# A change to a kernel

A Trainium2 kernel in Tile for eight cores. Each change is traced through the code before it is run; then its result is given, and at the end why.

## The inputs

From the reference program:

~~~python
D_MODEL = 2048
BATCH = 1
SEQ = 256
DEPTH = 1
D_MIX = D_MODEL
CONV_WIDTH = D_MIX // 4
CONV_GROUPS = 4
CONV_GROUP_DIM = CONV_WIDTH // CONV_GROUPS
CONV_K = 3
ATTN_HEAD_DIM = 64
ATTN_HEADS = (D_MIX // 4) // ATTN_HEAD_DIM
ATTN_KV_HEADS = 2
ATTN_WIDTH = ATTN_HEADS * ATTN_HEAD_DIM
ATTN_KV_WIDTH = ATTN_KV_HEADS * ATTN_HEAD_DIM
WINDOW = 128
ATTN_BLOCK = 128
GDN_HEAD_DIM = 128
GDN_WIDTH = D_MIX - CONV_WIDTH - ATTN_WIDTH
GDN_HEADS = GDN_WIDTH // GDN_HEAD_DIM
GDN_CONV_K = 4
GDN_CHUNK = 64
D_FF = 4 * D_MODEL
EPS = 1e-6
IN_SPLITS = (CONV_WIDTH, CONV_WIDTH, CONV_WIDTH,
             ATTN_WIDTH, ATTN_KV_WIDTH, ATTN_KV_WIDTH,
             GDN_WIDTH, GDN_WIDTH, GDN_WIDTH, GDN_WIDTH,
             GDN_HEADS, GDN_HEADS)
D_IN = sum(IN_SPLITS)
kernel_name = "hybrid_parallel_heads_conv_swa_gdn"
_drawn_inputs = setup_float32
def setup_float32(seed: int = 0) -> dict:
    key = jax.random.key(0)
    ks = jax.random.split(key, 18)
    f32 = jnp.float32
    def nrm(k, shape, scale):
        return jax.random.normal(k, shape, f32) * scale
    def gain(k, shape):
        return 1.0 + 0.05 * jax.random.normal(k, shape, f32)
    dt = jnp.exp(jax.random.uniform(ks[12], (DEPTH, GDN_HEADS), f32, math.log(1e-3), math.log(1e-1)))
    return {
        "x": nrm(ks[0], (BATCH, SEQ, D_MODEL), 1.0),
        "norm1_g": gain(ks[1], (DEPTH, D_MODEL)),
        "w_in": nrm(ks[2], (DEPTH, D_MODEL, D_IN), D_MODEL ** -0.5),
        "conv_w": nrm(ks[3], (DEPTH, CONV_K, CONV_WIDTH), CONV_K ** -0.5),
        "conv_out_g": gain(ks[4], (DEPTH, CONV_WIDTH)),
        "q_norm_g": gain(ks[5], (DEPTH, ATTN_HEAD_DIM)),
        "k_norm_g": gain(ks[6], (DEPTH, ATTN_HEAD_DIM)),
        "attn_sinks": nrm(ks[7], (DEPTH, ATTN_HEADS), 1.0),
        "attn_out_g": gain(ks[8], (DEPTH, ATTN_WIDTH)),
        "gdn_conv_w": nrm(ks[9], (DEPTH, GDN_CONV_K, 3 * GDN_WIDTH), GDN_CONV_K ** -0.5),
        "gdn_A_log": jnp.log(jax.random.uniform(ks[10], (DEPTH, GDN_HEADS), f32, 1.0, 16.0)),
        "gdn_dt_bias": dt + jnp.log(-jnp.expm1(-dt)),
        "gdn_norm_g": gain(ks[11], (DEPTH, GDN_HEAD_DIM)),
        "w_out": nrm(ks[13], (DEPTH, D_MIX, D_MODEL), D_MIX ** -0.5),
        "norm2_g": gain(ks[14], (DEPTH, D_MODEL)),
        "w_up": nrm(ks[15], (DEPTH, D_MODEL, D_FF), D_MODEL ** -0.5),
        "w_down": nrm(ks[16], (DEPTH, D_FF, D_MODEL), D_FF ** -0.5),
    }
def setup_float32(seed=0):
    import zlib
    import numpy as np
    out = dict(_drawn_inputs(seed))
    spreads = {}
    factors = {'conv_out_g': 2.78, 'attn_sinks': 64.0, 'attn_out_g': 2.87, 'gdn_norm_g': 2.981}
    for name, (base, spread) in spreads.items():
        noise = np.random.default_rng([zlib.crc32(name.encode()), seed]).standard_normal(out[name].shape)
        drawn = base * np.exp(spread * noise) if base else spread * noise
        out[name] = __import__('jax').numpy.asarray(drawn.astype(out[name].dtype))
    for name, factor in factors.items():
        out[name] = (out[name] * factor).astype(out[name].dtype)
    return out
def setup_inputs():
    return {k: jnp.asarray(v).astype(jnp.bfloat16) for k, v in setup_float32(0).items()}
~~~

## The kernel

This version passes the check below. Parts that the changes do not touch are left out, as marked.

~~~python
import concourse.bass as bass
from concourse import mybir
from concourse.replica_groups import get_hbm_peer
dt = mybir.dt
BF, F32, I32 = dt.bfloat16, dt.float32, dt.int32
ALU = mybir.AluOpType
AF = mybir.ActivationFunctionType
CORES = ("core_a", "core_b", "hbm")
BLOCKS = ("hbm", "core_a", "core_b")
GROUPS = [list(range(8))]
POOL = [mybir.EngineType.Pool]
EPS = 1e-6
# ... lines 13 to 28 left out
def kernel(tc, ins, outs):
# ... lines 30 to 35 left out
    V, A, G, T = nc.vector, nc.scalar, nc.gpsimd, nc.tensor
    with tc.sbuf_pool(name="sb", bufs=1) as sb, tc.psum_pool(name="ps", bufs=1) as ps:
        def pt_(tag, bufs, shape, d):
            return ps.tile(list(shape), d, name=tag, tag=tag, bufs=bufs)
        def acc(shape=(128, 512), d=F32):
            return pt_("acc", 3, shape, d)
        def at(shape=(128, 512), d=F32):
            return pt_("at", 2, shape, d)
        def cv(shape=(128, 512), d=F32):
            return pt_("cv", 1, shape, d)
# ... lines 46 to 48 left out
        def anyb(shape=(128, 512), d=F32):
            rot[0] += 1
            return (acc, acc, lambda *z: iv(0, *z), lambda *z: iv(1, *z))[rot[0] % 4](shape, d)
        cnt = [0]
        def S(shape, d=BF, name=None, tag=None, bufs=None):
            cnt[0] += 1
            nm = f"{name or 't'}{cnt[0]}"
            return sb.tile(list(shape), d, name=nm, tag=tag or nm, bufs=bufs or 1)
# ... lines 57 to 92 left out
        def wtile(nm, shape):
            wt[nm] = S(shape, BF, f"w{nm}", "w4", 8)
            return wt[nm]
        def big(nm, off, halves=2):
            t = wtile(nm, (128, 8, 256))
            for h in range(halves):
                n = 8 // halves
# ... lines 100 to 109 left out
        t = wtile("akcc", (128, 8, 2, 2, 64))
        seg(t, 0, 2048, 64, kv, 64)
        seg(t, 1, 512, 128, pr_sp, 128)
        t = wtile("aqcb", (128, 8, 2, 2, 64))
        seg(t, 0, 1536, 128, pr_sp, 128)
        seg(t, 1, 0, 128, pr_sp, 128)
        t = wtile("avcx", (128, 8, 2, 2, 64))
# ... lines 117 to 153 left out
        ident = S((128, 128), BF, "ident")
        G.memset(ident[:], 0.0)
        G.affine_select(out=ident[:], in_=ident[:], compare_op=ALU.not_equal,
# ... lines 157 to 161 left out
        xp = {}
        for nm in ("k", "v", "q", "yc"):
            xp[nm] = S((128, 260), BF, f"xp{nm}")
            G.memset(xp[nm][:, 0:4], 0.0)
# ... lines 166 to 179 left out
        ones_f = S((128, 128), F32, "onesf")
        V.memset(ones_f[:], 1.0)
        ones_b = S((128, 128), BF, "onesb")
        V.memset(ones_b[:], 1.0)
# ... lines 184 to 190 left out
        def heat(n, prev=None):
            for _ in range(n):
# ... lines 193 to 197 left out
        pg1 = at((128, 64), BF)
        T.transpose(pg1[:, 0:8], g1n[:], ident[0:8, 0:8])
# ... lines 200 to 203 left out
        for i in range(2):
            for k4 in range(4):
                k = 4 * i + k4
                pt = (acc, at, acc, cv)[k4]((128, 256), BF)
                for h in range(2):
                    lasttr = T.transpose(pt[:, 128 * h : 128 * h + 128],
                                xn[i][:, h, 128 * k4 : 128 * k4 + 128], ident[:])
                lastx = V.tensor_scalar(xT[:, k, :], pt[:], g1[:, k : k + 1], None, ALU.mult)
            for h in range(2):
                lastsq = A.activation(junk[:], xn[i][:, h, :], AF.Square, accum_out=ssq[:, h, i : i + 1])
# ... lines 214 to 216 left out
        sq_i = V.tensor_reduce(sq_[:], ssq[:], mybir.AxisListType.X, ALU.add)
        after(sq_i, lastx)
        P = S((128, 7, 2, 256), BF, "P", "P8")
        R = S((128, 7, 256), BF, "R")
        names = ["k", "v", "akcc", "aqcb", "avcx", "q", "z"]
        def exchange(pairs, stream):
            outs_ = [o for o, _ in pairs]
            with tc.collective(replica_groups=GROUPS, shared_outs=outs_, sems=len(outs_), stream=stream,
                               alternate_barrier_sems=True) as cc:
                for arm in tc.SwitchCoreId(POOL):
                    peer = get_hbm_peer(arm.pa)
                    for n, (o, src) in enumerate(pairs):
                        cc.remote_dma(o, src(1 - arm.logical % 2), remote_sem=cc.sems[n], pid=peer.peer_pid,
                                      routing_id=peer.peer_routing_id, dma_engine_mask=peer.peer_dma_mask)
                    inc = bin(peer.peer_dma_mask).count("1")
                for n, o in enumerate(outs_):
                    cc.wait_inc(cc.sems[n], inc, acquire=[o])
        def halves(nms):
            return [(R[:, names.index(n), :], lambda u, n=n: P[:, names.index(n), u, :]) for n in nms]
        exchange([(sqr[:], lambda u: sq_[:])], "x0")
        def lhs(nm, u, k):
            w = wt[nm]
# ... lines 239 to 241 left out
        def rsq(o, i, scale, lo=0, ec=0):
            A.activation(o, i, AF.Ln, scale=scale, bias=epsc[lo : lo + i.shape[0], ec : ec + 1])
            A.activation(o, o, AF.Exp, scale=-0.5)
        def sigm(t, y):
            A.activation(t, y, AF.Relu, bias=epsc[:, 2:3])
            A.activation(t, t, AF.Exp, scale=-1.0, bias=epsc[:, 2:3])
            A.activation(t, t, AF.Ln, bias=1.0)
            A.activation(t, t, AF.Exp, scale=-1.0)
        with tc.manual_schedule(engines={mybir.EngineType.PE, mybir.EngineType.Activation, mybir.EngineType.DVE}):
            def allgather(dst, src, stream=None, pat="R p f -> S p R f"):
                with tc.collective(replica_groups=GROUPS, shared_outs=[dst], sems=1, stream=stream) as cc:
                    (recv,) = cc.sems
                    inc = cc.remote_dma_broadcast_einops(dst, src, remote_sem=recv, repeat=pat)
                    cc.wait_inc(recv, inc, acquire=[dst])
            def go(gen, n=1):
                for _ in range(n):
                    next(gen, None)
            pps = {}
            def part(nm):
                ps_ = pps[nm] = [acc((128, 256)) for _ in range(2)]
                if nm in ("akcc", "aqcb", "avcx"):
                    order = [(u, k) for u in range(2) for k in range(8)]
                else:
                    order = [(u, 4 * h + k) for h in range(2) for u in range(2) for k in range(4)]
                for u, k in order:
                    T.matmul(ps_[u][:], lhsT=lhs(nm, u, k), rhs=xT[:, k, :], start=k == 0, stop=k == 7)
                    yield
            def dup(nm):
                return A.copy(wt[nm][:, :, 1, 0, :], wt[nm][:, :, 0, 0, :])
            def evac(nm, u, scaled=True):
                o = P[:, names.index(nm), u, :]
                if scaled:
                    V.tensor_tensor(o, pps[nm][u][:], rB[:], ALU.mult)
                else:
                    (V.tensor_copy if nm == "k" and u == 0 else A.copy)(o, pps[nm][u][:])
            def own(nm):
                return P[:, names.index(nm), bass.ds(par_dve, 1), :].rearrange("p o t -> p (o t)")
            def got(nm):
                return R[:, names.index(nm), :]
            ident_f = V.tensor_copy(identf[:], ident[:])
            triu = S((128, 128), F32, "triu")
            V.tensor_tensor(triu[:], jj[:], ii[:], ALU.is_le)
            gt = S((128, 128), F32, "gt")
            V.tensor_tensor(gt[:], jj[:], ii[:], ALU.is_gt)
            utb = S((128, 128), F32, "utb")
            V.tensor_tensor(utb[:], jj[:], ii[:], ALU.is_lt)
            xx = S((128, 128), I32, "xx")
            V.tensor_tensor(xx[:], ii[:], jj[:], ALU.bitwise_xor)
            xf = S((128, 128), F32, "xf")
            V.tensor_copy(xf[:], xx[:])
            xl = S((128, 128), I32, "xl")
            V.tensor_scalar(xl[:], xf[:].bitcast(I32), 23, None, ALU.logical_shift_right)
            xg = S((128, 128), F32, "xg")
            V.tensor_tensor(xg[:], xl[:], gt[:], ALU.mult)
            go(part("k"), 17)
            evac("k", 0, False)
            evac("k", 1, False)
            pg = at((128, 2, 16))
            for h in range(2):
                for k in range(8):
                    T.matmul(pg[:, h, :], lhsT=xT[:, k, 128 * h : 128 * h + 128], rhs=wgb[:, k, :],
                             start=k == 0, stop=k == 7)
            sp_ = S((128, 32), F32, "sp")
            sr_ = S((128, 32), F32, "sr")
            V.tensor_copy(sp_[:], pg[:].rearrange("p h c -> p (h c)"))
            exchange(halves(["k"]) + [(sr_[:], lambda u: sp_[:])], "x1")
            ss = S((128, 2), F32, "ss")
# ... lines 309 to 315 stand in the diff
            for h in range(2):
                V.tensor_scalar(dg[:, h, :], identf[:], r1[:, h : h + 1], None, ALU.mult)
# ... lines 318 to 324 stand in the diff
            V.tensor_copy(PT[:], pp[:, :])
            bs = at((128, 8))
# ... lines 327 to 333 stand in the diff
            def tapA(j):
                A.activation(cwd[j][:], ident[:], AF.Identity, scale=PT[:, 16 + j : 17 + j])
            for j in range(4, 7):
                tapV(j)
            tapA(7)
            dup("akcc")
            evac("v", 0, False)
            evac("v", 1, False)
            exchange(halves(["v"]), "x2")
            def conv(nm, tap0, pool_):
                pc = pool_((128, 256))
                for j in range(4):
                    T.matmul(pc[:], lhsT=cwd[tap0 + j][:], rhs=xp[nm][:, 1 + j : 257 + j], start=j == 0, stop=j == 3)
                return pc
            def sigm_(t, y):
                A.activation(t, y, AF.Relu, bias=epsc[:, 2:3])
                yield
                A.activation(t, t, AF.Exp, scale=-1.0, bias=epsc[:, 2:3])
                yield
                A.activation(t, t, AF.Ln, bias=1.0)
                yield
                A.activation(t, t, AF.Exp, scale=-1.0)
                yield
            tk = S((128, 256), F32, "ttk")
            V.tensor_tensor(tk[:], own("k"), got("k"), ALU.add)
            V.tensor_tensor(xp["k"][:, 4:260], tk[:], rB[:], ALU.mult)
            sA = S((128, 32), F32, "sA")
            V.tensor_tensor(sA[:], sp_[:], sr_[:], ALU.add)
            pak = part("akcc")
            go(pak, 5)
            pc = conv("k", 4, cv)
            thk = S((128, 256), F32, "thk", "th", 2)
            sink, alog, dtb = sc[:, 0:1], sc[:, 1:2], sc[:, 2:3]
            ea = S((128, 1), F32, "ea")
            A.activation(ea[:], alog, AF.Exp)
            ba = S((128, 2, 2), F32, "ba")
            pgv = sA[:].rearrange("p (h c) -> p h c", h=2)
            for kd in (1, 0):
                V.tensor_tensor(ba[:, kd, :], pgv[:, :, bass.ds(pid_dve + 8 * kd, 1)].rearrange("p h o -> p (h o)"),
                                r1[:], ALU.mult)
            zz = S((128, 2), F32, "zz")
# ... lines 375 to 428 stand in the diff
            V.reciprocal(ne[:], kss[:])
            V.tensor_tensor(ne[:], ne[:], nbeta[:], ALU.mult)
            NT = S((128, 2, 128), BF, "NT")
# ... lines 432 to 443 stand in the diff
            A.activation(rk[:], lnk[:], AF.Exp, scale=-0.5)
# ... lines 445 to 458 stand in the diff
                                  mybir.DependencyInfo(mybir.DependencyClass.Sync, mybir.DependencyReason.DATA), reason="late")
# ... lines 460 to 465 stand in the diff
                o = 0 if l % 2 == 0 else 384
                for h in range(2):
                    T.matmul(pw[h][:, o : o + 128], lhsT=NT[:, h, :], rhs=X[h], start=True, stop=True)
                    Wt[h] = S((128, 128), BF, f"W{l}{h}", f"W{h}", 3)
                    V.tensor_tensor(Wt[h][:], pw[h][:, o : o + 128], lmask[l][:], ALU.mult)
                    yield
                for h in range(2):
                    at_[h] = S((128, 256), BF, f"X{l}{h}", f"X{h}", 3)
                    if 0 < l < 6:
                        T.matmul(pw[h][:, 128:256], lhsT=XT[h], rhs=Wt[h][:], start=True, stop=True)
                    T.matmul(pw[h][:, 256:384], lhsT=Wt[h][:], rhs=XT[h], start=True, stop=True)
                    if 0 < l < 6:
                        A.copy(at_[h][:, 0:128], pw[h][:, 128:256])
                        X[h] = at_[h][:, 0:128]
                    else:
                        X[h] = Wt[h][:]
                    yield
                for h in range(2):
                    (V.tensor_copy if l == 6 and h == 0 else A.copy)(at_[h][:, 128:256], pw[h][:, 256:384])
                    XT[h] = at_[h][:, 128:256]
                yield
            v2 = S((128, 256), BF, "s2v")
            q2 = S((128, 256), BF, "s2q")
            kd0 = S((128, 128), BF, "kd0")
            kb1 = S((128, 128), BF, "kb1")
# ... lines 491 to 636 stand in the diff
                T.matmul(pS[b][:, n - 128 : n], lhsT=aq[:, 128 * b : 128 * b + 128], rhs=akn[:, n - 128 : n],
                         start=False, stop=True)
# ... lines 639 to 644 stand in the diff
            T.matmul(pwT[:], lhsT=kb1[:], rhs=XT[1], start=True, stop=True)
# ... lines 646 to 738 stand in the diff
            qe1 = S((128, 128), BF, "qe1")
            pq = cv((128, 256))
            qkT = S((128, 256), BF, "qkT")
            po0 = iv(0, (128, 128))
            po1 = iv(1, (128, 128))
            for h in range(2):
                sl = slice(128 * h, 128 * h + 128)
                T.matmul(pq[:, sl], lhsT=kT[:, sl], rhs=q2[:, sl], start=True, stop=True)
                V.scalar_tensor_tensor(qkT[:, sl], pq[:, sl], rk[:, h : h + 1], Dq[:, h, :], ALU.mult, ALU.mult)
                if h == 0:
                    T.matmul(po0[:], lhsT=vn0[:], rhs=qkT[:, 0:128], start=True, stop=True)
            V.tensor_tensor(qe1[:], q2[:, 128:256], egB1, ALU.mult)
            T.matmul(po1[:], lhsT=S1[:], rhs=qe1[:], start=True, stop=False)
            T.matmul(po1[:], lhsT=vn1[:], rhs=qkT[:, 128:256], start=False, stop=True)
            sqq = S((128, 256), BF, "sqq")
            A.activation(sqq[:], q2[:], AF.Square, scale=1.024)
            V.scalar_tensor_tensor(zg[:], zr[:], PT[:, 28:29], zt[:], ALU.mult, ALU.mult)
            M2 = [S((128, 128), BF, "M2") for _ in range(2)]
            ev2 = [S((128, 8, 128), BF, "ev2") for _ in range(2)]
            def gdn_out(po_, h):
                sl = slice(128 * h, 128 * h + 128)
                sq = S((128, 128), BF, f"osq{h}")
                A.activation(sq[:], po_[:], AF.Square)
                og = S((128, 128), F32, f"og{h}")
                V.tensor_tensor(og[:], po_[:], zg[:, sl], ALU.mult)
                pn = (cv, at)[h]((128, 128))
                T.matmul(pn[:], lhsT=c64[:], rhs=sqq[:, sl], start=True, stop=False)
                T.matmul(pn[:], lhsT=ones_b[:], rhs=sq[:], start=False, stop=True)
                rr = S((128, 128), F32, f"orr{h}")
                rsq(rr[:], pn[:], 1.0 / 128, 0, 1)
                V.tensor_tensor(M2[h][:], og[:], rr[:], ALU.mult)
                allgather(ev2[h][:], M2[h][:], stream=f"m{h}")
            gdn_out(po0, 0)
            gdn_out(po1, 1)
            pxo = at((128, 2, 256), BF)
            for j in range(2):
                for h in range(2):
                    T.transpose(pxo[:, j, 128 * h : 128 * h + 128], xo[:, h, 128 * j : 128 * j + 128], ident[:])
            xoT = S((128, 2, 256), F32, "xoT")
            A.copy(xoT[:], pxo[:])
            for j in range(2):
                p = acc((128, 256))
                for r in range(8):
                    T.matmul(p[:], lhsT=wo1[:, r, 128 * j : 128 * j + 128], rhs=ev1[:, r, :], start=r == 0, stop=r == 7)
                V.tensor_tensor(xoT[:, j, :], p[:], xoT[:, j, :], ALU.add)
        x1T = S((128, 2, 256), F32, "x1T")
        hm = [S((128, 2, 128), BF, "hm") for _ in range(2)]
        hall = [S((128, 8, 2, 128), BF, "hall") for _ in range(2)]
        s1q = S((128, 2, 256), BF, "s1q")
        for h in range(2):
            sl = slice(128 * h, 128 * h + 128)
            for j in range(2):
                p = acc((128, 128))
                for r in range(8):
                    T.matmul(p[:], lhsT=wo2[:, r, 128 * j : 128 * j + 128], rhs=ev2[h][:, r, :], start=r == 0, stop=r == 7)
                V.tensor_tensor(x1T[:, j, sl], p[:], xoT[:, j, sl], ALU.add)
                V.tensor_scalar(hm[h][:, j, :], x1T[:, j, sl], PT[:, 36 + j : 37 + j], None, ALU.mult)
            allgather(hall[h][:].rearrange("p r j t -> p r (j t)"), hm[h][:].rearrange("p j t -> p (j t)"), stream=f"h{h}")
        for j in range(2):
            A.activation(s1q[:, j, :], x1T[:, j, :], AF.Square)
        pss = at((128, 2))
        for h in range(2):
            for j in range(2):
                T.matmul(pss[:, h : h + 1], lhsT=s1q[:, j, 128 * h : 128 * h + 128], rhs=ones_b[:, 0:1],
# ... lines 803 to 806 left out
        allgather(ssa[:], ssm[:], stream="s")
        r2 = S((128, 2), F32, "r2")
        V.tensor_reduce(r2[:], ssa[:].rearrange("p r h -> p h r"), mybir.AxisListType.X, ALU.add)
        V.tensor_scalar(r2[:], r2[:], 1.0 / 2048, EPS, ALU.mult, ALU.add)
        V.reciprocal(r2[:], r2[:])
        px1 = at((128, 2, 256))
# ... lines 813 to 816 left out
        A.copy(x1n[:], px1[:])
        hg = [[None, None], [None, None]]
        for h in range(2):
            for gi in range(2):
# ... lines 821 to 830 left out
                t = S((128, 8, 512), BF, f"hg{h}{gi}", ("P8", "xx8", "csa", None)[2 * h + gi])
                allgather(t[:], hid[:].rearrange("p f t -> p (f t)"), stream=f"d{h}{gi}")
                hg[h][gi] = t
        def finish(p, h, c0, w):
            fin = S((128, w), BF, f"fin{h}{c0}")
            V.scalar_tensor_tensor(fin[:], p, r2[:, h : h + 1], x1n[:, h, c0 : c0 + w], ALU.mult, ALU.add)
            full = S((128, 8, w), BF, f"full{h}{c0}", None)
            allgather(full[:], fin[:], stream=f"q{h}{c0}")
# ... lines 839 to 852 left out
~~~

## The check

Each version is built for the chip and then run in the instruction-level simulator with its race detector on. The run must end, and the outputs must be finite and agree with the reference within bounds. A version can fail by a data race, a semaphore race, a deadlock, NaN or inf, wrong values, a read of memory that it has not written, or a refusal by the build. The simulator fills memory that was never written with NaN and refuses most reads of bytes that still belong to an earlier tile. Tile gives a tile its slot at its first write; tiles of one tag take their slots in the order in which the code first writes them, while other ready work may be reordered; a deadlock over slots is found when the kernel is built.

## Change 1, to the kernel above

~~~diff
--- before.py
+++ after.py
@@ -309,7 +309,13 @@
             V.tensor_tensor(ss[:], sq_[:], sqr[:], ALU.add)
             r1 = S((128, 2), F32, "r1")
             rsq(r1[:], ss[:], 1.0 / 2048)
+            lmask = [S((128, 128), BF, f"lm{l}") for l in range(7)]
+            def mklm(l):
+                V.scalar_tensor_tensor(lmask[l][:], xg[:], float(127 + l), ident[:], ALU.is_equal, ALU.max)
             dg = S((128, 2, 128), F32, "r1d")
+            mklm(0)
+            mklm(1)
+            mklm(2)
             rBp = at((128, 256))
             pv_ = part("v")
             go(pv_, 8)
@@ -318,7 +324,8 @@
                 T.matmul(rBp[:, 128 * h : 128 * h + 128], lhsT=ones_f[:], rhs=dg[:, h, :], start=True, stop=True)
             rB = S((128, 256), F32, "rB")
             A.copy(rB[:], rBp[:])
-            go(pv_, 4)
+            for l in range(3, 6):
+                mklm(l)
             pp = cv((128, 64), BF)
             T.transpose(pp[:, :], par[:], ident[0:64, 0:64])
             PT = S((128, 64), F32, "PT")
@@ -327,7 +334,7 @@
             T.matmul(bs[:, 0:8], lhsT=ones_b[0:1, :], rhs=small[:], start=True, stop=True)
             sc = S((128, 8), F32, "sc")
             V.tensor_copy(sc[:], bs[:, 0:8])
-            go(pv_, 5)
+            go(pv_, 9)
             cwd = [S((128, 128), BF, f"cwd{j}") for j in range(12)]
             def tapV(j):
                 V.tensor_scalar(cwd[j][:], ident[:], PT[:, 16 + j : 17 + j], None, ALU.mult)
@@ -375,54 +382,59 @@
             V.tensor_scalar(zz[:], ba[:, 1, :], dtb, None, ALU.add)
             beta = S((128, 2), F32, "beta")
             V.tensor_scalar(beta[:], ba[:, 0, :], -44.0, None, ALU.max)
+            for j in range(8, 12):
+                tapV(j)
+            mklm(6)
+            sgk = sigm_(thk[:], pc[:])
             az = S((128, 2), F32, "az")
+            lnz = S((128, 2), F32, "lnz")
             A.activation(az[:], zz[:], AF.Abs)
+            go(sgk)
             A.activation(az[:], az[:], AF.Exp, scale=-1.0)
-            lnz = S((128, 2), F32, "lnz")
+            go(sgk)
             A.activation(lnz[:], az[:], AF.Ln, bias=1.0)
             A.activation(beta[:], beta[:], AF.Exp, scale=-1.0)
-            lmask = [S((128, 128), BF, f"lm{l}") for l in range(7)]
-            def mklm(l):
-                V.scalar_tensor_tensor(lmask[l][:], xg[:], float(127 + l), ident[:], ALU.is_equal, ALU.max)
+            go(sgk, 3)
             gl = S((128, 2), F32, "gl")
             V.scalar_tensor_tensor(gl[:], zz[:], 0.0, lnz[:], ALU.max, ALU.add)
             V.tensor_scalar(gl[:], gl[:], ea[:, 0:1], -1.0, ALU.mult, ALU.mult)
             gtri = S((128, 2, 128), F32, "gtri")
             for h in range(2):
                 V.tensor_scalar(gtri[:, h, :], triu[:], gl[:, h : h + 1], None, ALU.mult)
+            go(pak, 12)
+            tv = S((128, 256), F32, "ttv")
+            V.tensor_tensor(tv[:], own("v"), got("v"), ALU.add)
+            V.tensor_tensor(xp["v"][:, 4:260], tv[:], rB[:], ALU.mult)
+            p1 = at((128, 256))
+            for h in range(2):
+                T.matmul(p1[:, 128 * h : 128 * h + 128], lhsT=gt[:], rhs=gtri[:, h, :], start=True, stop=True)
+            kT = S((128, 256), BF, "kT")
+            V.tensor_tensor(kT[:], pc[:], thk[:], ALU.mult)
+            paq = part("aqcb")
+            go(paq, 2)
+            sqk = S((128, 256), BF, "sqk")
+            A.activation(sqk[:], kT[:], AF.Square)
+            dT = S((128, 2, 128), F32, "dT")
+            A.activation(dT[:].rearrange("p a b -> p (a b)"), p1[:], AF.Exp)
             V.tensor_scalar(beta[:], beta[:], 1.0, None, ALU.add)
             V.reciprocal(beta[:], beta[:])
             nbeta = S((128, 2), F32, "nbeta")
             V.tensor_scalar(nbeta[:], beta[:], -1.0, None, ALU.mult)
-            sgk = sigm_(thk[:], pc[:])
-            go(sgk, 5)
-            go(pak, 12)
-            evac("akcc", 0)
-            mklm(0)
-            mklm(1)
-            p1 = at((128, 256))
-            for h in range(2):
-                T.matmul(p1[:, 128 * h : 128 * h + 128], lhsT=gt[:], rhs=gtri[:, h, :], start=True, stop=True)
-            paq = part("aqcb")
-            go(paq, 2)
-            evac("akcc", 1)
-            kT = S((128, 256), BF, "kT")
-            V.tensor_tensor(kT[:], pc[:], thk[:], ALU.mult)
-            dT = S((128, 2, 128), F32, "dT")
-            sqk = S((128, 256), BF, "sqk")
-            A.activation(dT[:].rearrange("p a b -> p (a b)"), p1[:], AF.Exp)
-            A.activation(sqk[:], kT[:], AF.Square)
             gp = iv(0, (128, 2, 128))
             for h in range(2):
                 T.matmul(gp[:, h, :], lhsT=kT[:, 128 * h : 128 * h + 128],
                          rhs=kT[:, 128 * h : 128 * h + 128], start=True, stop=True)
             DTs = S((128, 2, 128), F32, "DTs")
+            evac("akcc", 0)
             for h in range(2):
                 V.tensor_tensor(DTs[:, h, :], dT[:, h, :], utb[:], ALU.mult)
-            go(paq, 2)
             pk2 = iv(1, (128, 2))
             for h in range(2):
                 T.matmul(pk2[:, h : h + 1], lhsT=sqk[:, 128 * h : 128 * h + 128], rhs=ones_b[:, 0:1], start=True, stop=True)
+            pcv = conv("v", 8, at)
+            go(paq, 14)
+            thv = S((128, 256), F32, "thv", "th", 2)
+            sgv = sigm_(thv[:], pcv[:])
             kss = S((128, 2), F32, "kss")
             kssi = V.tensor_scalar(kss[:], pk2[:], EPS, None, ALU.add)
             ne = S((128, 2), F32, "ne")
@@ -432,12 +444,7 @@
             for h in range(2):
                 V.scalar_tensor_tensor(NT[:, h, :], gp[:, h, :], ne[:, h : h + 1], DTs[:, h, :], ALU.mult, ALU.mult)
                 V.tensor_tensor(NT[:, h, :], NT[:, h, :], ident[:], ALU.add)
-            p3 = at((128, 256))
-            T.matmul(p3[:, 0:128], lhsT=ones_f[:], rhs=gtri[:, 1, :], start=True, stop=True)
-            T.matmul(p3[:, 128:129], lhsT=triu[:], rhs=gl[:, 1:2], start=True, stop=True)
-            T.matmul(p3[:, 129:130], lhsT=gt[:], rhs=gl[:, 0:1], start=True, stop=True)
-            T.matmul(p3[:, 130:131], lhsT=ones_f[:], rhs=gl[:, 1:2], start=True, stop=True)
-            eg = S((128, 131), F32, "eg")
+            evac("akcc", 1)
             lnk = S((128, 2), F32, "lnk")
             A.activation(lnk[:], kss[:], AF.Ln)
             rk = S((128, 2), F32, "rk")
@@ -445,14 +452,14 @@
             sk = S((128, 2), F32, "sk")
             A.activation(sk[:], lnk[:], AF.Exp, scale=0.5)
             dup("avcx")
+            go(sgv, 3)
+            eg = S((128, 131), F32, "eg")
             egB1, egc1, ekd0 = eg[:, 0:128], eg[:, 128:129], eg[:, 129:130]
             ctap = [S((128, 64), BF, f"ctap{j}") for j in range(3)]
             for j in range(3):
                 gi_ = G.tensor_scalar(ctap[j][64:128, :], ident[64:128, 64:128], PT[64:128, 32 + j : 33 + j], None, ALU.mult)
                 tc.add_manual_dep(gi_.ins, kssi.ins.name,
                                   mybir.DependencyInfo(mybir.DependencyClass.Sync, mybir.DependencyReason.DATA), reason="late")
-            for j in range(8, 12):
-                tapV(j)
             for j in range(4):
                 gi_ = G.tensor_scalar(cwd[j][:], ident[:], PT[:, 16 + j : 17 + j], None, ALU.mult)
                 tc.add_manual_dep(gi_.ins, kssi.ins.name,
@@ -460,6 +467,11 @@
             X = [ident[:], ident[:]]
             XT = [ident[:], ident[:]]
             pw = [iv(h, (128, 512)) for h in range(2)]
+            NEG = -1.0e30
+            mcur = S((128, 128), BF, "mcur")
+            mprev = S((128, 128), BF, "mprev")
+            V.tensor_scalar(mcur[:], utb[:], NEG, None, ALU.mult)
+            V.tensor_scalar(mprev[:], utb[:], 1.0, -NEG, ALU.subtract, ALU.mult)
             Wt = [None, None]
             at_ = [None, None]
             def inv(l):
@@ -491,146 +503,114 @@
             E = {nm: S((128, 256), BF, f"E{nm}") for nm in ("akcc", "aqcb", "avcx")}
             hi = slice(64, 128)
             yc = xp["yc"]
+            p3 = at((128, 256))
+            kds = S((128, 2), F32, "kds")
+            pav = part("avcx")
             lv = inv(0)
             go(lv)
-            go(paq, 2)
-            go(lv)
-            go(paq, 4)
+            go(pav, 2)
+            go(lv)
+            go(pav, 2)
             evac("aqcb", 0)
-            kds = S((128, 2), F32, "kds")
-            go(lv)
-            go(paq, 2)
-            go(lv)
-            go(paq, 5)
-            go(lv)
-            A.activation(eg[:], p3[:, 0:131], AF.Exp)
-            mklm(2)
+            go(lv)
+            go(pav, 2)
+            go(lv)
+            go(pav, 2)
+            go(lv)
+            go(sgv)
             evac("aqcb", 1)
-            pav = part("avcx")
             lv = inv(1)
             go(lv)
+            go(pav, 2)
+            go(lv)
+            go(pav, 2)
+            V.tensor_tensor(v2[:], pcv[:], thv[:], ALU.mult)
+            go(lv)
+            go(pav, 2)
+            go(lv)
             go(pav, 3)
             go(lv)
-            go(pav, 3)
-            tv = S((128, 256), F32, "ttv")
-            V.tensor_tensor(tv[:], own("v"), got("v"), ALU.add)
-            go(lv)
-            go(pav, 3)
-            go(lv)
-            go(lv)
-            V.tensor_tensor(kds[:, 0:1], rk[:, 0:1], ekd0, ALU.mult)
-            V.tensor_scalar(kds[:, 1:2], egc1, -1.0, None, ALU.mult)
-            V.tensor_tensor(xp["v"][:, 4:260], tv[:], rB[:], ALU.mult)
-            mklm(3)
-            pk = at((128, 256), BF)
-            for h in range(2):
-                T.transpose(pk[:, 128 * h : 128 * h + 128], kT[:, 128 * h : 128 * h + 128], ident[:])
-            go(pav, 3)
-            A.activation(kd0[:], pk[:, 0:128], AF.Identity, scale=kds[:, 0:1])
-            A.activation(kb1[:], pk[:, 128:256], AF.Identity, scale=kds[:, 1:2])
+            evac("avcx", 0)
+            pq_ = part("q")
             lv = inv(2)
             go(lv)
-            go(pav, 5)
-            go(lv)
-            mklm(4)
-            evac("avcx", 0)
-            pcv = conv("v", 8, cv)
-            thv = S((128, 256), F32, "thv", "th", 2)
-            sgv = sigm_(thv[:], pcv[:])
-            go(lv)
-            go(lv)
-            go(sgv)
-            go(lv)
+            T.matmul(p3[:, 0:128], lhsT=ones_f[:], rhs=gtri[:, 1, :], start=True, stop=True)
+            go(lv)
+            go(pq_, 2)
             evac("avcx", 1)
             exchange(halves(["akcc", "aqcb", "avcx"]), "x3")
-            pq_ = part("q")
-            go(pq_, 6)
-            go(sgv)
+            go(lv)
+            T.matmul(p3[:, 128:129], lhsT=triu[:], rhs=gl[:, 1:2], start=True, stop=True)
+            T.matmul(p3[:, 129:130], lhsT=gt[:], rhs=gl[:, 0:1], start=True, stop=True)
+            T.matmul(p3[:, 130:131], lhsT=ones_f[:], rhs=gl[:, 1:2], start=True, stop=True)
+            go(lv)
+            go(pq_, 2)
+            go(lv)
+            A.activation(eg[:], p3[:, 0:131], AF.Exp)
+            pvt = at((128, 256), BF)
+            vb = S((128, 2, 128), BF, "vb")
+            for h in range(2):
+                T.transpose(pvt[:, 128 * h : 128 * h + 128], v2[:, 128 * h : 128 * h + 128], ident[:])
             lv = inv(3)
             go(lv)
-            go(pq_, 3)
-            go(lv)
-            go(pq_, 4)
-            Dq = S((128, 2, 128), F32, "Dq")
-            V.tensor_tensor(Dq[:, 0, :], dT[:, 0, :], triu[:], ALU.mult)
-            mklm(5)
-            go(lv)
-            go(pq_, 4)
-            go(lv)
-            go(sgv)
-            go(lv)
-            evac("q", 0)
-            evac("q", 1)
-            go(sgv)
-            br = S((128, 2), F32, "br")
-            V.tensor_tensor(br[:], beta[:], rk[:], ALU.mult)
-            pz_ = part("z")
-            lv = inv(4)
-            go(lv)
-            go(pz_, 4)
-            go(lv)
-            V.tensor_tensor(v2[:], pcv[:], thv[:], ALU.mult)
-            go(pz_, 4)
-            go(lv)
-            go(pz_, 4)
-            go(lv)
-            go(lv)
-            mklm(6)
+            go(pq_, 2)
+            go(lv)
+            go(pq_, 2)
             hs = S((64, 256), BF, "hs")
             hq = S((64, 256), BF, "hq")
             for nm in ("akcc", "aqcb"):
                 V.tensor_tensor(E[nm][:], own(nm), got(nm), ALU.add)
+            go(lv)
+            go(pq_, 2)
+            go(lv)
+            go(pq_, 3)
+            go(lv)
             A.activation(hs[:], E["akcc"][0:64, :], AF.Square)
-            go(pz_, 5)
-            pvt = at((128, 256), BF)
-            vb = S((128, 2, 128), BF, "vb")
-            for h in range(2):
-                T.transpose(pvt[:, 128 * h : 128 * h + 128], v2[:, 128 * h : 128 * h + 128], ident[:])
-            lv = inv(5)
+            A.activation(hq[:], E["aqcb"][0:64, :], AF.Square)
+            V.tensor_tensor(kds[:, 0:1], rk[:, 0:1], ekd0, ALU.mult)
+            V.tensor_scalar(kds[:, 1:2], egc1, -1.0, None, ALU.mult)
+            lv = inv(4)
+            go(lv)
+            go(pq_, 4)
             go(lv)
             pkn = at((64, 256))
             T.matmul(pkn[:], lhsT=ones_b[0:64, 0:64], rhs=hs[:], start=True, stop=True)
-            go(lv)
+            pqs = cv((128, 2))
+            for h in range(2):
+                T.matmul(pqs[:, h : h + 1], lhsT=hq[:, 128 * h : 128 * h + 128], rhs=ones_b[0:64, 0:1], start=True, stop=True)
             V.tensor_tensor(E["avcx"][:], own("avcx"), got("avcx"), ALU.add)
-            A.activation(hq[:], E["aqcb"][0:64, :], AF.Square)
-            go(lv)
-            go(lv)
-            go(lv)
             V.tensor_tensor(yc[hi, 4:260], E["akcc"][hi, :], E["avcx"][hi, :], ALU.mult)
-            evac("z", 0)
-            evac("z", 1)
-            exchange(halves(["q", "z"]), "x4")
-            pqs = acc((128, 2))
-            for h in range(2):
-                T.matmul(pqs[:, h : h + 1], lhsT=hq[:, 128 * h : 128 * h + 128], rhs=ones_b[0:64, 0:1], start=True, stop=True)
+            go(lv)
+            go(pq_, 2)
+            go(lv)
             hr = S((64, 256), F32, "hr")
             rsq(hr[:], pkn[:], 1.0 / 64)
             qs = S((128, 2), F32, "qs")
             rsq(qs[:], pqs[:], 1.0 / 64)
-            lv = inv(6)
-            go(lv)
-            pv = acc((128, 2, 64), BF)
-            for h in range(2):
-                T.transpose(pv[:, h, :], E["avcx"][0:64, 128 * h : 128 * h + 128], ident[0:64, 0:64])
-            go(lv)
-            V.tensor_scalar(vb[:, 0, :], pvt[:, 0:128], sk[:, 0:1], None, ALU.mult)
+            go(lv)
+            evac("q", 0)
+            pz_ = part("z")
+            lv = inv(5)
+            go(lv)
+            go(pz_, 2)
+            go(lv)
             gqk = S((64, 1), F32, "gqk")
             V.tensor_tensor(gqk[:], PT[0:64, 29:30], PT[0:64, 30:31], ALU.mult)
             akn = S((64, 256), BF, "akn")
             V.scalar_tensor_tensor(akn[:], E["akcc"][0:64, :], gqk[:, 0:1], hr[:], ALU.mult, ALU.mult)
-            go(lv)
             py = cv((128, 256))
             for j in range(3):
                 T.matmul(py[hi, :], lhsT=ctap[j][hi, :], rhs=yc[hi, 2 + j : 258 + j], start=j == 0, stop=j == 2)
             go(lv)
-            go(lv)
-            NEG = -1.0e30
-            mcur = S((128, 128), BF, "mcur")
-            mprev = S((128, 128), BF, "mprev")
-            V.tensor_scalar(mcur[:], utb[:], NEG, None, ALU.mult)
-            V.tensor_scalar(mprev[:], utb[:], 1.0, -NEG, ALU.subtract, ALU.mult)
+            go(pz_, 2)
+            go(lv)
+            go(pz_, 2)
+            go(lv)
+            evac("q", 1)
+            V.tensor_scalar(qs[:], qs[:], 0.125, None, ALU.mult)
+            cr = S((128, 256), BF, "cr")
             aq = E["aqcb"][0:64, :]
-            pS = [acc((128, 256)) for _ in range(2)]
+            pS = [at((128, 256)), acc((128, 256))]
             for b in range(2):
                 n = 128 * (b + 1)
                 T.matmul(pS[b][:, n - 128 : n], lhsT=ident[:], rhs=mcur[:], start=True, stop=False)
@@ -639,6 +619,52 @@
                 if b:
                     T.matmul(pS[b][:, 0:128], lhsT=ident[:], rhs=mprev[:], start=True, stop=False)
                     T.matmul(pS[b][:, 0:128], lhsT=aq[:, 128:256], rhs=akn[:, 0:128], start=False, stop=True)
+            mx = S((128, 2), F32, "mx")
+            nm_ = S((128, 2), F32, "nm")
+            den = S((128, 2), F32, "den")
+            es = S((128, 2), F32, "es")
+            lv = inv(6)
+            go(lv)
+            go(pz_, 2)
+            go(lv)
+            V.tensor_tensor(cr[hi, :], py[hi, :], E["aqcb"][hi, :], ALU.mult)
+            csq = S((128, 256), BF, "csq")
+            A.activation(csq[hi, :], cr[hi, :], AF.Square)
+            go(lv)
+            go(pz_, 2)
+            V.tensor_reduce(mx[:, 0:1], pS[0][:, 0:128], mybir.AxisListType.X, ALU.max)
+            go(lv)
+            go(lv)
+            V.tensor_scalar(vb[:, 0, :], pvt[:, 0:128], sk[:, 0:1], None, ALU.mult)
+            br = S((128, 2), F32, "br")
+            V.tensor_tensor(br[:], beta[:], rk[:], ALU.mult)
+            V.tensor_reduce(mx[:, 1:2], pS[1][:], mybir.AxisListType.X, ALU.max)
+            V.tensor_tensor(mx[:], mx[:], qs[:], ALU.mult)
+            V.tensor_scalar(nm_[:], mx[:], sink, -1.0, ALU.max, ALU.mult)
+            pcs = cv((1, 256))
+            T.matmul(pcs[:], lhsT=ones_b[hi, 0:1], rhs=csq[hi, :], start=True, stop=True)
+            V.tensor_scalar(vb[:, 1, :], pvt[:, 128:256], sk[:, 1:2], None, ALU.mult)
+            cs1 = S((1, 256), F32, "cs1")
+            V.tensor_copy(cs1[:], pcs[:])
+            csa = S((1, 8, 256), F32, "csa", "csa")
+            allgather(csa[:], cs1[:], stream="c")
+            pv = at((128, 2, 64), BF)
+            for h in range(2):
+                T.transpose(pv[:, h, :], E["avcx"][0:64, 128 * h : 128 * h + 128], ident[0:64, 0:64])
+            pk = acc((128, 256), BF)
+            for h in range(2):
+                T.transpose(pk[:, 128 * h : 128 * h + 128], kT[:, 128 * h : 128 * h + 128], ident[:])
+            A.activation(kd0[:], pk[:, 0:128], AF.Identity, scale=kds[:, 0:1])
+            A.activation(kb1[:], pk[:, 128:256], AF.Identity, scale=kds[:, 1:2])
+            pr = [S((128, 256), BF, f"pr{b}") for b in range(2)]
+            prT = [S((128, 256), BF, f"prT{b}") for b in range(2)]
+            av = S((128, 2, 64), BF, "av")
+            V.tensor_copy(av[:], pv[:])
+            for b in range(2):
+                n = 128 * (b + 1)
+                A.activation(pr[b][:, 0:n], pS[b][:, 0:n], AF.Exp, scale=qs[:, b : b + 1], bias=nm_[:, b : b + 1],
+                             accum_out=den[:, b : b + 1])
+            A.activation(es[:], nm_[:], AF.Exp, bias=sink)
             pu = iv(0, (128, 128))
             T.matmul(pu[:], lhsT=XT[0], rhs=vb[:, 0, :], start=True, stop=True)
             pwT = iv(1, (128, 128))
@@ -646,93 +672,72 @@
             vn0 = S((128, 128), BF, "vn0")
             V.tensor_scalar(vn0[:], pu[:], br[:, 0:1], None, ALU.mult)
             wT = S((128, 128), BF, "wT")
-            A.copy(wT[:], pwT[:])
+            V.tensor_copy(wT[:], pwT[:])
+            go(pz_, 4)
+            pP = [at((128, 256), BF) for b in range(2)]
+            T.transpose(pP[0][:, 0:128], pr[0][:, 0:128], ident[:])
             pS1 = iv(0, (128, 128))
             T.matmul(pS1[:], lhsT=kd0[:], rhs=vn0[:], start=True, stop=True)
-            mx = S((128, 2), F32, "mx")
-            nm_ = S((128, 2), F32, "nm")
-            den = S((128, 2), F32, "den")
-            es = S((128, 2), F32, "es")
-            V.tensor_scalar(qs[:], qs[:], 0.125, None, ALU.mult)
-            V.tensor_reduce(mx[:, 0:1], pS[0][:, 0:128], mybir.AxisListType.X, ALU.max)
-            V.tensor_scalar(vb[:, 1, :], pvt[:, 128:256], sk[:, 1:2], None, ALU.mult)
+            V.tensor_copy(prT[0][:, 0:128], pP[0][:, 0:128])
             S1 = S((128, 128), BF, "S1")
             A.copy(S1[:], pS1[:])
+            for j in range(2):
+                T.transpose(pP[1][:, 128 * j : 128 * j + 128], pr[1][:, 128 * j : 128 * j + 128], ident[:])
+            V.tensor_copy(prT[1][:], pP[1][:])
             pu1 = iv(1, (128, 128))
             T.matmul(pu1[:], lhsT=XT[1], rhs=vb[:, 1, :], start=True, stop=False)
             T.matmul(pu1[:], lhsT=wT[:], rhs=S1[:], start=False, stop=True)
-            V.tensor_reduce(mx[:, 1:2], pS[1][:], mybir.AxisListType.X, ALU.max)
-            V.tensor_tensor(mx[:], mx[:], qs[:], ALU.mult)
-            V.tensor_scalar(nm_[:], mx[:], sink, -1.0, ALU.max, ALU.mult)
+            go(pz_, 5)
             vn1 = S((128, 128), BF, "vn1")
             V.tensor_scalar(vn1[:], pu1[:], br[:, 1:2], None, ALU.mult)
-            pr = [S((128, 256), BF, f"pr{b}") for b in range(2)]
-            prT = [S((128, 256), BF, f"prT{b}") for b in range(2)]
-            for b in range(2):
-                n = 128 * (b + 1)
-                A.activation(pr[b][:, 0:n], pS[b][:, 0:n], AF.Exp, scale=qs[:, b : b + 1], bias=nm_[:, b : b + 1],
-                             accum_out=den[:, b : b + 1])
-            A.activation(es[:], nm_[:], AF.Exp, bias=sink)
-            cr = S((128, 256), BF, "cr")
-            V.tensor_tensor(cr[hi, :], py[hi, :], E["aqcb"][hi, :], ALU.mult)
-            csq = S((128, 256), BF, "csq")
-            A.activation(csq[hi, :], cr[hi, :], AF.Square)
-            av = S((128, 2, 64), BF, "av")
-            V.tensor_copy(av[:], pv[:])
-            pcs = at((1, 256))
-            T.matmul(pcs[:], lhsT=ones_b[hi, 0:1], rhs=csq[hi, :], start=True, stop=True)
-            cs1 = S((1, 256), F32, "cs1")
-            V.tensor_copy(cs1[:], pcs[:])
-            csa = S((1, 8, 256), F32, "csa", "csa")
-            allgather(csa[:], cs1[:], stream="c")
-            po = acc((128, 2, 64))
-            for b in range(2):
-                pP = at((128, 256), BF)
-                for j in range(b + 1):
-                    T.transpose(pP[:, 128 * j : 128 * j + 128], pr[b][:, 128 * j : 128 * j + 128], ident[:])
-                V.tensor_copy(prT[b][:, 0 : 128 * (b + 1)], pP[:, 0 : 128 * (b + 1)])
             V.tensor_tensor(xp["q"][:, 4:260], own("q"), got("q"), ALU.add)
             pcq = conv("q", 0, cv)
+            thq = S((128, 256), F32, "thq", "th", 2)
+            sgq = sigm_(thq[:], pcq[:])
+            po = acc((128, 2, 64))
             for b in range(2):
                 for j in range(b + 1):
                     T.matmul(po[:, b, :], lhsT=prT[b][:, 128 * j : 128 * j + 128], rhs=av[:, j, :],
                              start=j == 0, stop=j == b)
-            thq = S((128, 256), F32, "thq", "th", 2)
-            sgq = sigm_(thq[:], pcq[:])
-            go(sgq, 2)
-            zr = S((128, 256), F32, "zr")
             V.tensor_tensor(den[:], den[:], es[:], ALU.add)
             rden = S((128, 2), F32, "rden")
             V.reciprocal(rden[:], den[:])
+            evac("z", 0)
+            evac("z", 1)
+            exchange(halves(["q", "z"]), "x4")
             aos = S((128, 2), F32, "aos")
             jk = S((128, 2, 64), F32, "jk")
+            go(sgq)
             for b in range(2):
                 A.activation(jk[:, b, :], po[:, b, :], AF.Square, scale=rden[:, b : b + 1], accum_out=aos[:, b : b + 1])
             rsq(aos[:], aos[:], 1.0 / 64)
-            V.tensor_tensor(zr[:], own("z"), got("z"), ALU.add)
-            V.tensor_tensor(aos[:], aos[:], rden[:], ALU.mult)
-            ao = S((128, 2, 64), BF, "ao")
-            for b in range(2):
-                V.tensor_scalar(ao[:, b, :], po[:, b, :], aos[:, b : b + 1], None, ALU.mult)
-            pa = at((64, 256), BF)
-            for b in range(2):
-                T.transpose(pa[:, 128 * b : 128 * b + 128], ao[:, b, :], ident[:])
-            M1 = S((128, 256), BF, "M1")
-            V.tensor_scalar(M1[0:64, :], pa[:], PT[0:64, 31:32], None, ALU.mult)
             cs2 = S((1, 256), F32, "cs2")
             pair = (pid_dve // 2) * 2
             V.tensor_tensor(cs2[:], csa[:, bass.ds(pair, 1), :].rearrange("p o t -> p (o t)"),
                             csa[:, bass.ds(pair + 1, 1), :].rearrange("p o t -> p (o t)"), ALU.add)
             pcb = at((128, 256))
             T.matmul(pcb[hi, :], lhsT=ones_f[0:1, 64:128], rhs=cs2[:], start=True, stop=True)
+            V.tensor_tensor(aos[:], aos[:], rden[:], ALU.mult)
+            ao = S((128, 2, 64), BF, "ao")
+            for b in range(2):
+                V.tensor_scalar(ao[:, b, :], po[:, b, :], aos[:, b : b + 1], None, ALU.mult)
             crr = S((128, 256), F32, "crr")
             rsq(crr[hi, :], pcb[hi, :], 1.0 / 128, 64)
+            pa = at((64, 256), BF)
+            for b in range(2):
+                T.transpose(pa[:, 128 * b : 128 * b + 128], ao[:, b, :], ident[:])
+            M1 = S((128, 256), BF, "M1")
+            V.tensor_scalar(M1[0:64, :], pa[:], PT[0:64, 31:32], None, ALU.mult)
             V.scalar_tensor_tensor(M1[hi, :], cr[hi, :], PT[hi, 35:36], crr[hi, :], ALU.mult, ALU.mult)
             ev1 = S((128, 8, 256), BF, "ev1")
             allgather(ev1[:], M1[:], stream="a")
-            go(sgq, 3)
-            V.tensor_tensor(Dq[:, 1, :], dT[:, 1, :], triu[:], ALU.mult)
+            go(sgq, 4)
+            Dq = S((128, 2, 128), F32, "Dq")
+            for h in range(2):
+                V.tensor_tensor(Dq[:, h, :], dT[:, h, :], triu[:], ALU.mult)
             V.tensor_tensor(q2[:], pcq[:], thq[:], ALU.mult)
+            zr = S((128, 256), F32, "zr")
+            V.tensor_tensor(zr[:], own("z"), got("z"), ALU.add)
             zt = S((128, 256), F32, "zt")
             go(sigm_(zt[:], zr[:]), 5)
             zg = S((128, 256), F32, "zg")
~~~

### Trace

1. Hunks in order.
- 309: `lmask`/`mklm` move up; masks 0-2 are made (DVE, SBUF).
- 318 and 327: masks 3-5 replace `go(pv_, 4)`; `go(pv_, 5)` becomes 9.
- 375: taps 8-11, mask 6 and the `sgk` steps move up; `kT`, `p1` and `conv("v", 8, at)` are reordered; `evac("akcc", 0)` moves later; `go(paq, 14)`.
- 432 and 445: `p3` leaves; `evac("akcc", 1)` and `go(sgv, 3)` arrive; `tapV` leaves.
- 460: `mcur` and `mprev` move up.
- 491: the parts are spread differently over the `inv` levels; `p3` is written in level 2; `pqs` goes to `cv`; `pS[0]` goes to `at`; exchange x4 leaves.
- 639: maxima, `pcs`, `pv` (`at`), `pk` (now `acc`) and the softmax exps.
- 646: `pP` becomes two `at` tiles; z is evacuated and x4 issued after `conv("q", 0, cv)`; the tail is reordered.

2. Mask inputs: `xg` and `ident` are written before `mklm(0)`. Values 127 to 133 are covered by 3+3+1 calls, and `mklm(6)` precedes `inv(6)`. Closed. `dg` is still written before the `rBp` matmuls.

3. Part counts: v takes 8+9=17, akcc 5+12=17, aqcb 2+14=16, avcx 2·4 then 2+2+2+3=17, q 2+2, then 2+2+2+3, then 4+2=19. z takes 2+2+2 in level 5, 2+2 in level 6, then 4+5=19. Each reaches its 16 matmuls before both of its evacuations, save that `evac("avcx", 0)` needs only the first 8. Closed.

4. Sigmoid generators: `sgk` takes 1+1+3=5, enough for four steps. `sgv` takes 3+1=4, finished before `V.tensor_tensor(v2[:], pcv[:], thv[:], ALU.mult)`. `sgq` takes 1+4=5, finished before `q2`. Closed. `conv("v", 8, at)` uses `cwd[8..11]`, written by the earlier `tapV` loop, and `xp["v"]`, written just above it.

5. Tag `cv`, one slot: `pp`, `pc`, `pqs`, `py`, `pcs`, `pcq`. `pc` ends at `kT`; `pqs` ends at the Ln inside `rsq(qs...)`, in level 4; `py` ends at `cr` early in level 6; `pcs` ends at the `cs1` copy. Each last reader is written before the next first write and does not depend on it. Closed.

6. Tag `at`, two slots: `p1`, `pcv`, `p3`, `pvt`, `pkn`, `pS[0]`, `pv`, `pP[0]`, `pP[1]`. `p3` takes the slot `p1` frees at the `dT` exp. `pvt` follows `v2`, the last reader of `pcv`. `pkn` takes the slot of `p3`, freed by the `eg` exp. `pS[0]` takes the slot of `pkn`, freed by the Ln for `hr`. `pv` needs the slot of `pvt`, freed by the `vb[:, 1, :]` line, which DVE meets without needing `pv`. `pP[0]` and `pP[1]` need `pv` (freed by `av`) and `pS[0]` (freed by the `pr[0]` exp). This tag gives no cycle of its own.

7. Tag `acc`, three slots, first trips. akcc holds two and aqcb u=0 takes the third. aqcb u=1 starts at its ninth matmul, inside `go(paq, 14)`, and takes the slot of `evac("akcc", 0)`, written before it. avcx u=0 takes the slot of `evac("akcc", 1)`; avcx u=1 starts in level 1, after both aqcb evacuations. q takes two, with the avcx evacuations before its fifth matmul. No cycle up to here.

8. Tag `acc`, last trips. z orders its matmuls as four of u=0, four of u=1, and so on, so both z tiles are open after the fifth, in level 5. With `evac("q", 0)` done, the live tiles are z0, z1 and q1. `evac("q", 1)` at the end of level 5 frees one slot, and `pS = [at((128, 256)), acc((128, 256))]` gives it to `pS[1]`. The slots now hold z0, z1 and `pS[1]`. Then comes `pk = acc((128, 256), BF)`, first written by the PE transposes. Which slot can be free by then?

9. z0 and z1: only 10 of 16 z matmuls have been issued in level 6. The rest are `go(pz_, 4)` and `go(pz_, 5)`, on PE after the `pk` transposes, and `evac("z", 0)` is later still. Neither can release.

10. `pS[1]`: its readers are the DVE `mx[:, 1:2]` reduce, written before `pk`, and the ScalarE exp `A.activation(pr[b][:, 0:n], pS[b][:, 0:n], AF.Exp, ...)` for b=1. On ScalarE the lines just before that loop are `A.activation(kd0[:], pk[:, 0:128], ...)` and the one for `kb1`. Both need `pk`.

11. Can ScalarE run the exp first? The block is `tc.manual_schedule` with PE, Activation and DVE listed, so these three engines keep the written order; the Trainium skill also gives ScalarE's queue as strict FIFO. The ring is therefore closed: the `pk` transpose waits for `pS[1]`'s slot, that slot waits for the `pr[1]` exp, and the exp stands behind `kd0`, which waits for the `pk` transpose. The old code had `pk` in `at`, and z was evacuated before `pS`, so no such ring existed there.

12. Does another tile free an `acc` slot? `pqs` and `pv` no longer use the tag, and `po` comes later. Nothing else holds one of the three, and `acc` fixes `bufs` at 3. The ring stands on every schedule.

13. Exchange x4: `V.tensor_tensor(xp["q"][:, 4:260], own("q"), got("q"), ALU.add)` reads `R` at the q index. The only transfer that writes that slice is `exchange(halves(["q", "z"]), "x4")`, now written after it. x1, x2 and x3 carry k, v, akcc, aqcb and avcx, and `R` is never filled in the printed lines. This is a second fault: a read of bytes never written, met only when the kernel runs.

14. Remaining places: `zr` reads `got("z")` after x4. `egc1` and `ekd0` are read after the `eg` exp. `csa` is gathered well before `cs2`. `pcb` and `pa` take the slots of the two `pP` tiles, freed by the `prT` copies. `sk` is written before `vb`. The `iv` tiles `pu` and `pwT` follow `inv(6)`, whose evacuations are already written. These close.

15. Ranking: the slot cycle of steps 8-11 is certain and is found when the kernel is built, before any simulated read. The unwritten `R` slice would fail the run if the build got that far. The forecast is a deadlock over the `acc` slots at `pk`.

Verdict before the run: it deadlocks (chance of passing: 2 in 100).

### Result

The version deadlocked.

~~~text
concourse.bass_interp.DeadlockException: Deadlock detected!
Tile acc_4434 (needed by I-4435, InstMatmult from kernel.py::656) is waiting for a slot of tag 'acc' (without tag= or offset=, a tile's tag is its name) of pool 'ps' (bufs=3); all of that tag's slots are held by acc_4350, acc_4351, acc_4383.
Tile wd1328_196 (needed by I-197, InstDMACopy from kernel.py::150) is waiting for a slot of tag 'w4' of pool 'sb' (bufs=8); all of that tag's slots are held by wd0021_175, wd0122_178, wd0223_181, wd0324_184, wd1025_187, wd1126_190, wd1227_193, wz13_144.
If the tiles on a line above must be live at the same time, raise bufs= for their tag or give some of them another tag.
Core 0, ins I-4436, InstMatmult from kernel.py::656 deadlocked waiting for instruction I-4435, InstMatmult from kernel.py::656 to start in instruction I-4436
Core 0, ins I-4437, InstActivation from kernel.py::657 deadlocked waiting for instruction I-4436, InstMatmult from kernel.py::656 to complete in instruction I-4437
Core 0, ins I-4437, InstActivation from kernel.py::657 deadlocked waiting for instruction I-4435, InstMatmult from kernel.py::656 to complete in instruction I-4437
Core 0, ins I-4438, InstActivation from kernel.py::658 deadlocked waiting for instruction I-4436, InstMatmult from kernel.py::656 to complete in instruction I-4438
Core 0, ins I-4438, InstActivation from kernel.py::658 deadlocked waiting for instruction I-4437, InstActivation from kernel.py::657 to start in instruction I-4438
Core 0, ins I-4445, InstActivation from kernel.py::665 deadlocked waiting for instruction I-4438, InstActivation from kernel.py::658 to start in instruction I-4445
Core 0, ins I-4446, InstActivation from kernel.py::665 deadlocked waiting for instruction I-4445, InstActivation from kernel.py::665 to start in instruction I-4446
Core 0, ins I-4447, InstActivation from kernel.py::667 deadlocked waiting for instruction I-4446, InstActivation from kernel.py::665 to start in instruction I-4447
[cut]
~~~

## Trying a fix

Steps 8 to 11 found it: `acc_4434` is `pk`; `acc_4350` and `acc_4351` are z0 and z1, `acc_4383` is `pS[1]`; I-4437 and I-4438 (`kd0`, `kb1`) hold back the exps. Tag `cv` is free there. Step 13's early read of `R` also needs x4 moved up.

~~~diff
--- before.py
+++ after.py
@@ -652,5 +652,5 @@
             for h in range(2):
                 T.transpose(pv[:, h, :], E["avcx"][0:64, 128 * h : 128 * h + 128], ident[0:64, 0:64])
-            pk = acc((128, 256), BF)
+            pk = cv((128, 256), BF)
             for h in range(2):
                 T.transpose(pk[:, 128 * h : 128 * h + 128], kT[:, 128 * h : 128 * h + 128], ident[:])
@@ -691,4 +691,7 @@
             vn1 = S((128, 128), BF, "vn1")
             V.tensor_scalar(vn1[:], pu1[:], br[:, 1:2], None, ALU.mult)
+            evac("z", 0)
+            evac("z", 1)
+            exchange(halves(["q", "z"]), "x4")
             V.tensor_tensor(xp["q"][:, 4:260], own("q"), got("q"), ALU.add)
             pcq = conv("q", 0, cv)
@@ -703,7 +706,4 @@
             rden = S((128, 2), F32, "rden")
             V.reciprocal(rden[:], den[:])
-            evac("z", 0)
-            evac("z", 1)
-            exchange(halves(["q", "z"]), "x4")
             aos = S((128, 2), F32, "aos")
             jk = S((128, 2, 64), F32, "jk")
~~~

`pk` takes the `cv` slot that the `cs1` copy frees, and `pcq` takes it after `kb1`; both releases are written first. `po` gets `pS[1]`'s slot after the exps. All 16 z matmuls precede the moved evacuations, and x4 then precedes both reads of `R`. The risk is a hidden fault in left-out lines or in the reordered collectives, since x4 still follows the `csa` gather. Passing is likelier than not. Chance of passing: 80 in 100.

The patched version passed the check.

The run confirms both changes together, in the check and not on a chip; neither was tested alone. The patch cures the fault: `pk` no longer needs a slot of `acc`. It gives up the change's late x4, so the `xp["q"]` add and `conv("q", 0, cv)` now stand behind both z evacuations. The q half could also be sent alone once `evac("q", 1)` is written.

## Why change 1 failed

A tile's first write waits until a slot of its tag is free, and under `tc.manual_schedule` a listed engine cannot pass an earlier instruction in its written order to reach the access that would free one; the message and the kernel's `bufs` and engine list show this. Before the change `pk` stood in `at` and z was evacuated before `pS`. The second fault's rule: a received slice may be read only after the exchange that fills it; before the change x4 stood before that read, and change 1 put it after.

On a chip. The build stops while the instructions are being ordered, so no program exists and nothing reaches a chip.

The trace in hindsight. Steps 8 to 11 decided it, and the message bears them out. The counts in step 3 recount correctly. Its exception is not needed: 17 `avcx` steps are written before `evac("avcx", 0)`, so that part too reaches its 16 matmuls before both evacuations.

Step 13's fault was never met on its own, because the build stopped first. Its reading rests on the printed lines, and the patched version issues x4 before the `xp["q"]` add.

Step 14's closing of the remaining `iv` tiles rests on a left-out definition.

To carry over. When a PSUM tile is moved to another tag under a manual schedule, list that tag's live tiles at its first write and check that a slot is free or that at least one of them can finish all its remaining writes and reads without waiting for the new tile, be it through data, an engine's order or a slot.
